# A change to a kernel

A Trainium2 kernel in Tile for eight cores. Each change is traced through the code before it is run; then its result is given, and at the end why.

## The inputs

From the reference program:

~~~python
D_MODEL = 1024
BATCH = 1
SEQ = 2048
DEPTH = 1
N_MEM = 256
RMS_EPS = 1e-6
RG_HEADS = 8
RG_HEAD_DIM = 64
RG_W = RG_HEADS * RG_HEAD_DIM
CONV_WIDTH = 4
LRU_C = 8.0
DA_HEADS = 4
DA_HEAD_DIM = 64
DA_V_DIM = 2 * DA_HEAD_DIM
DA_W = DA_HEADS * DA_V_DIM
LAYER_INDEX = 1
LAMBDA_INIT = 0.8 - 0.6 * math.exp(-0.3 * (LAYER_INDEX - 1))
Q_BLOCK = 128
XA_HEADS = 4
XA_HEAD_DIM = 128
XA_W = XA_HEADS * XA_HEAD_DIM
D_MIX = RG_W + DA_W + XA_W
IN_SPLITS = [RG_W, RG_W,
             DA_HEADS * 2 * DA_HEAD_DIM, DA_HEADS * 2 * DA_HEAD_DIM,
             DA_W, DA_W,
             XA_W, XA_W]
D_IN = sum(IN_SPLITS)
kernel_name = "hymba_style_rglru_diffattn_memxattn_layer"
_first_inputs = setup_float32
_narrow_inputs = setup_float32
~~~

The reference program's inputs, by name, type and shape, before any split over the cores:

~~~text
x: bfloat16 [1, 2048, 1024]
mem: bfloat16 [1, 256, 1024]
g_pre: bfloat16 [1024]
g_mem: bfloat16 [1024]
w_in: bfloat16 [1024, 4096]
w_mem_kv: bfloat16 [1024, 1024]
conv_w: bfloat16 [4, 512]
conv_b: bfloat16 [512]
w_rg_a: bfloat16 [8, 64, 64]
b_rg_a: bfloat16 [512]
w_rg_x: bfloat16 [8, 64, 64]
b_rg_x: bfloat16 [512]
lru_lambda: bfloat16 [512]
lambda_q1: bfloat16 [64]
lambda_k1: bfloat16 [64]
lambda_q2: bfloat16 [64]
lambda_k2: bfloat16 [64]
g_subln: bfloat16 [128]
w_out: bfloat16 [1536, 1024]
g_post: bfloat16 [1024]
~~~

## The kernel

This version passes the check below.

~~~python
import math
import ml_dtypes
import numpy as np
from concourse import bass, mybir
from concourse.replica_groups import get_cc_xor_peer_info
F32 = mybir.dt.float32
BF = mybir.dt.bfloat16
I32 = mybir.dt.int32
AF = mybir.ActivationFunctionType
OP = mybir.AluOpType
AX = mybir.AxisListType
ET = mybir.EngineType
POOL = ET.Pool
LAMBDA_INIT = 0.8 - 0.6 * math.exp(-0.3 * 0)
EPS = 1e-6
RGX, RGG, DQ, DK, DV, DG, XQ, XG = range(8)
SAFE_PROD = (8.0 * 60.0) ** 2
NEG = -1e30
def input_shard_spec():
    return {}
def kernel(tc, ins, outs):
    from contextlib import ExitStack
    nc = tc.nc
    out = outs[0]
    x, mem = ins["x"], ins["mem"]
    sp, act, dve, pe, pool = nc.sync, nc.scalar, nc.vector, nc.tensor, nc.gpsimd
    pid = nc.partition_id()
    h = pid // 2
    j = pid % 2
    ident_np = np.eye(128, dtype=np.float32)
    tri_np = np.triu(np.ones((128, 128), dtype=np.float32))
    neg_np = (1.0 - np.tril(np.ones((128, 128), dtype=np.float32))) * NEG
    cbf = nc.inline_tensor(np.concatenate([ident_np, tri_np, neg_np], axis=1).astype(ml_dtypes.bfloat16), name="cbf_tab")
    jt = np.zeros((8, 128, 4), dtype=np.float32)
    for r in range(8):
        jt[r, :, 0] = r % 2
        jt[r, :, 1] = 1 - r % 2
        jt[r, :, 2] = (1 - r % 2) * NEG
    jtab = nc.inline_tensor(jt, name="j_tab")
    with ExitStack() as es:
        big = es.enter_context(tc.sbuf_pool(name="big", bufs=1))
        wk = es.enter_context(tc.sbuf_pool(name="wk", bufs=2))
        def T(shape, dt, name):
            return big.tile(shape, dt, name=name)
        k_par = [T([128, 1024], BF, f"k_par{m}") for m in range(2)]
        v_par = T([128, 8, 130], BF, "v_par")
        tail_par = T([128, 8, 4], BF, "tail_par")
        carr = T([128, 2, 16], F32, "carr")
        kmax = T([128, 2, 2], F32, "kmax")
        yRA = T([128, 2, 4, 2, 128], BF, "yRA")
        yRD = [T([128, 4, 128], BF, f"yRD{c}") for c in range(2)]
        G = [T([128, 8, 1024], BF, f"G{c}") for c in range(2)]
        consts = T([128, 384], BF, "consts")
        ident, tri, negm = consts[:, 0:128], consts[:, 128:256], consts[:, 256:384]
        jv = T([128, 4], F32, "jv")
        w = T([128, 8, 8, 128], BF, "w")
        wkv = T([128, 8, 2, 128], BF, "wkv")
        wo = T([128, 12, 1024], BF, "wo")
        prow_g = T([16, 128], BF, "prow_g")
        prow = T([16, 128], BF, "prow")
        lamr = T([128, 4, 64], BF, "lamr")
        wga = T([128, 128], BF, "wga")
        wgx = T([128, 128], BF, "wgx")
        gpost = T([128, 1024], BF, "gpost")
        xres = T([128, 2, 1024], BF, "xres")
        early_cm = tc.sbuf_pool(name="early", bufs=1)
        early = early_cm.__enter__()
        xn = early.tile([128, 8, 1024], BF, name="xn")
        memn = T([128, 2, 1024], BF, "memn")
        xv = x[0].rearrange("(i j p) d -> p j i d", j=2, p=128)
        wv = ins["w_in"].rearrange("(k p) (g h f) -> p k h g f", p=128, g=8, h=4)
        def load_x(q):
            sp.dma_start(out=xn[:, 2 * q : 2 * q + 2, :], in_=xv[:, bass.ds(j, 1), 2 * q : 2 * q + 2, :].rearrange("p a i d -> p (a i) d"))
        def load_w(g):
            sp.dma_start(out=w[:, :, g, :], in_=wv[:, :, bass.ds(h, 1), g, :].rearrange("p k a f -> p k (a f)"))
        act.dma_start(out=consts[:], in_=cbf[:, :])
        act.dma_start(out=prow_g[0:8, :], in_=ins["g_pre"].rearrange("(k p) -> k p", p=128))
        act.dma_start(out=prow_g[8:16, :], in_=ins["g_mem"].rearrange("(k p) -> k p", p=128))
        wkvv = ins["w_mem_kv"].rearrange("(k p) (g h f) -> p k h g f", p=128, g=2, h=4)
        load_x(0)
        load_x(1)
        load_x(2)
        load_w(RGX)
        load_x(3)
        for g in (DK, DV, DQ):
            load_w(g)
        sp.dma_start(out=memn[:], in_=mem[0].rearrange("(b p) d -> p b d", p=128))
        for g in range(2):
            sp.dma_start(out=wkv[:, :, g, :], in_=wkvv[:, :, bass.ds(h, 1), g, :].rearrange("p k a f -> p k (a f)"))
        for g in (XQ, RGG, DG, XG):
            load_w(g)
        wov = ins["w_out"].rearrange("(k p) d -> p k d", p=128)
        xr = x[0].rearrange("(c h j p) d -> p c h j d", c=2, h=4, j=2)
        xr4 = x[0].rearrange("(t a j b p) d -> t p a j b d", t=4, a=2, j=2, b=2)
        def load_wo(k):
            pool.memset(wo[0:1, k, 0:1], 0.0)
            sp.dma_start(out=wo[:, k : k + 2, :], in_=wov[:, k : k + 2, :])
        def load_post():
            pool.memset(gpost[0:1, 0:1], 0.0)
            sp.dma_start(out=gpost[:], in_=ins["g_post"].rearrange("(a f) -> a f", a=1).broadcast_to([128, 1024]))
            sp.dma_start(out=xres[:, 0, :], in_=xr[:, 0, bass.ds(h, 1), bass.ds(j, 1), :].rearrange("p a b d -> p (a b d)"))
            for t in (2, 3):
                src = xr4[t, :, bass.ds(pid // 4, 1), bass.ds(j, 1), bass.ds(h % 2, 1), :].rearrange("p a j b d -> p (a j b d)")
                sp.dma_start(out=xres[64 * t - 128 : 64 * t - 64, 1, :], in_=src)
        pool.dma_start(out=jv[:], in_=jtab[bass.ds(pid, 1), :, :].rearrange("a p f -> (a p) f"))
        pool.memset(prow[:], 0.0)
        pool.dma_start(out=prow[0:4, :], in_=ins["conv_w"][:, bass.ds(h * 128, 128)])
        for n, nm in enumerate(["conv_b", "b_rg_a", "b_rg_x", "lru_lambda"]):
            pool.dma_start(out=prow[4 + n : 5 + n, :], in_=ins[nm].rearrange("(a f) -> a f", a=1)[:, bass.ds(h * 128, 128)])
        pool.dma_start(out=prow[8:9, :], in_=ins["g_subln"].rearrange("(a f) -> a f", a=1))
        pool.memset(wga[:], 0.0)
        pool.memset(wgx[:], 0.0)
        for t, nm in ((wga, "w_rg_a"), (wgx, "w_rg_x")):
            for e in range(2):
                pool.dma_start(out=t[64 * e : 64 * e + 64, 64 * e : 64 * e + 64], in_=ins[nm][bass.ds(h * 2 + e, 1), :, :].rearrange("a p f -> (a p) f"))
        for n, nm in enumerate(["lambda_q1", "lambda_k1", "lambda_q2", "lambda_k2"]):
            pool.dma_start(out=lamr[:, n, :], in_=ins[nm].rearrange("(a f) -> a f", a=1).broadcast_to([128, 64]))
        eps_c = T([128, 1], F32, "eps_c")
        dve.memset(eps_c[:], EPS)
        c16 = T([128, 1], F32, "c16")
        dve.memset(c16[:], 0.0625)
        ind = T([128, 4], BF, "ind")
        dve.memset(ind[:], 0.0)
        dve.memset(ind[0:64, 0:1], 1.0)
        dve.memset(ind[64:128, 1:2], 1.0)
        dve.memset(ind[:, 2:3], 0.5 ** 0.5)
        ones3 = T([3, 1], BF, "ones3")
        dve.memset(ones3[:], 1.0)
        psS = es.enter_context(tc.psum_pool(name="psS", bufs=4))
        psO = es.enter_context(tc.psum_pool(name="psO", bufs=1))
        slots = {"n": 0, "all": True}
        def stile(dt=F32, n=512):
            slots["n"] += 1
            if slots["all"] and slots["n"] % 2:
                return psO.tile([128, n], dt, name="s_ps", tag=f"o{slots['n'] // 2 % 4}")
            return psS.tile([128, n], dt, name="s_ps", tag="s")
        hnT = T([128, 8, 1024], BF, "hnT")
        memT = T([128, 8, 256], BF, "memT")
        k_own = [T([128, 1024], BF, f"k_own{m}") for m in range(2)]
        v_own = T([128, 8, 130], BF, "v_own")
        tail_own = T([128, 8, 4], BF, "tail_own")
        qz = [T([128, 1024], BF, f"qz{m}") for m in range(2)]
        xqT = T([128, 1024], BF, "xqT")
        kmT = T([128, 256], BF, "kmT")
        vm = T([128, 2, 130], BF, "vm")
        sg = {g: T([128, 1024], BF, f"sg{g}") for g in (RGG, DG, XG)}
        rgx = T([128, 8, 132], BF, "rgx")
        yA = T([128, 2, 4, 2, 128], BF, "yA")
        yD = [T([128, 4, 128], BF, f"yD{c}") for c in range(2)]
        pool.memset(v_own[:, :, 128:130], 1.0)
        pool.memset(vm[:, :, 128:130], 1.0)
        for m in range(2):
            oh = slice(64 - 64 * m, 128 - 64 * m)
            for t in (k_own[m], k_par[m]):
                pool.memset(t[oh, :], 0.0)
                pool.memset(t[64 - 64 * m : 65 - 64 * m, :], 1.0)
        ss = T([128, 16], F32, "ss")
        rst = T([128, 16], F32, "rst")
        pG = T([128, 16], F32, "pG")
        gpre, gmem = pG[:, 0:8], pG[:, 8:16]
        def blk(t, b0, n, f=128):
            return t.rearrange("p (b f) -> p b f", f=f)[:, b0 : b0 + n, :]
        def rsqrt_mean(o, s, n):
            act.activation(o, s, AF.Ln, scale=1.0 / n, bias=eps_c[:])
            act.activation(o, o, AF.Exp, scale=-0.5)
        def norm_stats(src, blks, base, late=False):
            hb = []
            for n, b in enumerate(blks):
                sq = wk.tile([128, 1024], BF, name="sqk", tag="sqk")
                col = ss[:, base + b : base + b + 1]
                if n % 2 and not late:
                    dve.scalar_tensor_tensor(sq[:], src[:, b, :], 1.0, src[:, b, :], OP.mult, OP.mult, accum_out=col)
                else:
                    act.activation(sq[:], src[:, b, :], AF.Square, accum_out=col)
                if n % 2:
                    rsqrt_mean(rst[:, base + b - 1 : base + b + 1], ss[:, base + b - 1 : base + b + 1], 1024)
                    for bb in (b - 1, b):
                        t = src[:, bb, :] if late else early.tile([128, 1024], BF, name="hn", tag="hn", bufs=4)
                        dve.tensor_scalar(t if late else t[:], src[:, bb, :], rst[:, base + bb : base + bb + 1], None, OP.mult)
                        hb.append(t)
            return hb
        def norm_tr(hb, dstT, g, col0, late=False):
            W = len(hb) * 128
            for dk in range(8):
                ps = stile(BF, 1024)
                for b, t in enumerate(hb):
                    pe.transpose(ps[:, b * 128 : b * 128 + 128], t[:, dk * 128 : dk * 128 + 128], ident)
                o = dstT[:, dk, col0 : col0 + W]
                if dk % 2 and not late:
                    act.activation(o, ps[:, 0:W], AF.Copy, scale=g[:, dk : dk + 1])
                else:
                    dve.tensor_scalar(o, ps[:, 0:W], g[:, dk : dk + 1], None, OP.mult)
        def projT(g, hf):
            ps = stile()
            for dk in range(8):
                pe.matmul(ps[:], w[:, dk, g, :], hnT[:, dk, hf * 512 : hf * 512 + 512], start=dk == 0, stop=dk == 7)
            return ps
        def gate_half(g, hf, ps=None):
            ps = ps or projT(g, hf)
            th = wk.tile([128, 512], BF, name="th", tag="th")
            act.activation(th[:], ps[:], AF.Tanh, scale=0.5)
            dve.scalar_tensor_tensor(sg[g][:, hf * 512 : hf * 512 + 512], th[:], 1.0, ps[:], OP.add, OP.mult)
        def gate(g):
            for hf in range(2):
                gate_half(g, hf)
        def proj_k(hf):
            cs = slice(hf * 512, hf * 512 + 512)
            ps = projT(DK, hf)
            act.copy(k_own[0][0:64, cs], ps[0:64, :])
            dve.tensor_copy(k_own[1][64:128, cs], ps[64:128, :])
        def proj_v(hf):
            ps = stile()
            for b in range(4):
                for dk in range(8):
                    pe.matmul(ps[:, b * 128 : b * 128 + 128], hnT[:, dk, (4 * hf + b) * 128 : (4 * hf + b) * 128 + 128], w[:, dk, DV, :], start=dk == 0, stop=dk == 7)
            dve.tensor_copy(v_own[:, 4 * hf : 4 * hf + 4, 0:128], blk(ps[:], 0, 4))
        def proj_x(hf):
            ps = projT(RGX, hf)
            act.copy(rgx[:, 4 * hf : 4 * hf + 4, 4:132], blk(ps[:], 0, 4))
            act.copy(tail_own[:, 4 * hf : 4 * hf + 4, :], blk(ps[:], 0, 4)[:, :, 124:128])
        es.enter_context(tc.manual_schedule())
        act.preload_act_table_set("natural_log_exp_and_others")
        pps = stile(BF, 1024)
        pe.transpose(pps[:, 0:16], prow_g[:], ident[0:16, 0:16])
        dve.tensor_copy(pG[:], pps[:, 0:16])
        hb = norm_stats(xn, (0, 1, 2, 3), 0)
        norm_tr(hb, hnT, gpre, 0)
        hb = norm_stats(xn, (4, 5, 6, 7), 0)
        proj_x(0)
        proj_k(0)
        norm_tr(hb, hnT, gpre, 512)
        early_cm.__exit__(None, None, None)
        rgp = es.enter_context(tc.sbuf_pool(name="rgp", bufs=1, reuse_waits="tile"))
        def R(shape, dt, name):
            return rgp.tile(shape, dt, name=name)
        proj_x(1)
        with tc.collective(
            replica_groups=[list(range(8))],
            shared_outs=[k_par[0][:], k_par[1][:], v_par[:], tail_par[:], carr[:], kmax[:], yRA[:], yRD[0][:], yRD[1][:], G[0][:], G[1][:]],
            sems=11,
        ) as cc:
            s_t, s_kv, s_c, s_a, s_y0, s_y1, s_y2, s_g0, s_g1, s_g2, s_g3 = cc.sems
            s_y = (s_y0, s_y1, s_y2)
            def arms():
                for arm in tc.SwitchCoreId([POOL], n=256):
                    def peer(x, arm=arm):
                        p = get_cc_xor_peer_info(arm.logical, x, node_id_4=arm.node_id_4)
                        return p, bin(p.peer_dma_mask).count("1")
                    yield arm, arm.logical % 8, peer
            def send(p, dst, src, sem):
                cc.remote_dma(dst, src, remote_sem=sem, pid=p.peer_pid, routing_id=p.peer_routing_id, dma_engine_mask=p.peer_dma_mask)
            for arm, me, peer in arms():
                p, n = peer(1)
                send(p, tail_par[:], tail_own[:], s_t)
                cc.wait_inc(s_t, n, acquire=[tail_par[:]])
            for m in range(2):
                pool.memset(qz[m][64 - 64 * m : 128 - 64 * m, :], 0.0)
            pT = T([128, 16], F32, "pT")
            pps = stile(BF, 1024)
            pe.transpose(pps[:, 0:16], prow[:], ident[0:16, 0:16])
            dve.tensor_copy(pT[:], pps[:, 0:16])
            cw = pT[:, 0:4]
            cb, ba, bx, lrl, gsub = (pT[:, 4 + n : 5 + n] for n in range(5))
            drv = T([128, 8], F32, "drv")
            ba2, bx2, m4sp, m512sp, gs4, lamn, m8sp = (drv[:, n : n + 1] for n in range(7))
            dve.tensor_scalar(ba2, ba, 0.5, None, OP.mult)
            dve.tensor_scalar(bx2, bx, 0.5, None, OP.mult)
            sp1 = T([128, 4], F32, "sp1")
            dve.tensor_scalar(sp1[:, 2:3], lrl, -1.0, 0.0, OP.mult, OP.max)
            dve.scalar_tensor_tensor(sp1[:, 0:1], sp1[:, 2:3], 2.0, lrl, OP.mult, OP.add)
            act.activation(sp1[:, 1:2], sp1[:, 0:1], AF.Exp, scale=-1.0)
            act.activation(sp1[:, 1:2], sp1[:, 1:2], AF.Ln, bias=1.0)
            dve.tensor_add(sp1[:, 3:4], sp1[:, 1:2], sp1[:, 2:3])
            dve.tensor_scalar(m4sp, sp1[:, 3:4], -4.0, None, OP.mult)
            dve.tensor_scalar(m8sp, sp1[:, 3:4], -8.0, None, OP.mult)
            dve.tensor_scalar(m512sp, sp1[:, 3:4], -512.0, None, OP.mult)
            dve.tensor_scalar(gs4, gsub, 0.5 * (1.0 - LAMBDA_INIT), None, OP.mult)
            lp = T([128, 2, 64], F32, "lp")
            ls = T([128, 2], F32, "ls")
            for n in range(2):
                dve.tensor_mul(lp[:, n, :], lamr[:, 2 * n, :], lamr[:, 2 * n + 1, :])
            dve.tensor_reduce(ls[:], lp[:], AX.X, OP.add)
            act.activation(ls[:], ls[:], AF.Exp)
            dve.tensor_sub(lamn, ls[:, 1:2], ls[:, 0:1])
            dve.tensor_scalar(lamn, lamn, -LAMBDA_INIT, None, OP.add)
            proj_k(1)
            tps = T([128, 9, 4], BF, "tps")
            dve.memset(tps[:, 0, :], 0.0)
            dve.tensor_copy(tps[:, 1:9, :], tail_par[:])
            hal = T([128, 8, 4], F32, "hal")
            dve.tensor_scalar(hal[:], tps[:, 0:8, :], jv[:, 1:2], None, OP.mult)
            dve.scalar_tensor_tensor(rgx[:, :, 0:4], tps[:, 1:9, :], jv[:, 0:1], hal[:], OP.mult, OP.add)
            xc = R([128, 8, 128], F32, "xc")
            xcb = R([128, 1024], BF, "xcb")
            dve.tensor_scalar(xc[:], rgx[:, :, 4:132], cw[:, 3:4], cb, OP.mult, OP.add)
            for k in (2, 1, 0):
                o = xc[:] if k else blk(xcb[:], 0, 8)
                dve.scalar_tensor_tensor(o, rgx[:, :, 1 + k : 129 + k], cw[:, k : k + 1], xc[:], OP.mult, OP.add)
            bq = T([128, 8], F32, "bq")
            nk = T([128, 8], F32, "nk")
            def norms2(pair, col):
                sk = wk.tile([128, 1024], BF, name="sqk", tag="sqk")
                for m in range(2):
                    hr = slice(64 * m, 64 * m + 64)
                    pool.tensor_mul(sk[hr, :], pair[m][hr, :], pair[m][hr, :])
                def mm():
                    ps = stile()
                    for b in range(8):
                        pe.matmul(ps[:, 2 * b : 2 * b + 2], sk[:, b * 128 : b * 128 + 128], ind[:, 0:2], start=True, stop=True)
                    dve.tensor_reduce(col, ps[:, 0:16].rearrange("p (b m) -> p m b", m=2), AX.X, OP.max)
                return mm
            def norms1(src, n, col):
                sk = wk.tile([128, 1024], BF, name="sqk", tag="sqk")
                pool.tensor_mul(sk[:, 0 : 128 * n], src, src)
                def mm():
                    ps = stile()
                    for b in range(n):
                        pe.matmul(ps[:, b : b + 1], sk[:, b * 128 : b * 128 + 128], ind[:, 2:3], start=True, stop=True)
                    dve.tensor_reduce(col, ps[:, 0:n], AX.X, OP.max)
                return mm
            mm_k = norms2(k_own, kmax[:, 0, :])
            hb = norm_stats(memn, (0, 1), 8, True)
            proj_v(0)
            proj_v(1)
            def proj_q(hf):
                ps = projT(DQ, hf)
                act.copy(qz[0][0:64, hf * 512 : hf * 512 + 512], ps[0:64, :])
                dve.tensor_copy(qz[1][64:128, hf * 512 : hf * 512 + 512], ps[64:128, :])
            proj_q(0)
            mm_k()
            load_wo(0)
            for arm, me, peer in arms():
                p, n = peer(1)
                for m in range(2):
                    hr = slice(64 * m, 64 * m + 64)
                    send(p, k_par[m][hr, :], k_own[m][hr, :], s_kv)
                send(p, v_par[:], v_own[:], s_kv)
                send(p, kmax[:, 1, :], kmax[:, 0, :], s_kv)
            proj_q(1)
            mm_q = norms2(qz, bq[:, 0:2])
            load_wo(2)
            cown = T([128, 16], F32, "cown")
            def rg_gate(wg, b2, th):
                for hf in range(2):
                    ps = stile()
                    pe.matmul(ps[:], wg[:], xcb[:, hf * 512 : hf * 512 + 512], start=True, stop=True)
                    act.activation(th[:, hf * 512 : hf * 512 + 512], ps[:], AF.Tanh, scale=0.5, bias=b2)
            thr = R([128, 1024], F32, "thr")
            thi = R([128, 1024], BF, "thi")
            a = R([128, 8, 128], F32, "a")
            a2 = R([128, 1024], F32, "a2")
            u = R([128, 8, 128], F32, "u")
            hs = xc[:].rearrange("p b f -> p (b f)")
            af, uf = a[:].rearrange("p b f -> p (b f)"), u[:].rearrange("p b f -> p (b f)")
            rg_gate(wga, ba2, thr)
            rg_gate(wgx, bx2, thi)
            dve.scalar_tensor_tensor(uf, thi[:], 1.0, xcb[:], OP.add, OP.mult)
            act.activation(a2[:], thr[:], AF.Exp, scale=m8sp, bias=m8sp)
            act.preload_act_table_set("natural_log_exp_and_others")
            dve.tensor_scalar(a2[:], a2[:], 1.0 - 2.0 ** -24, None, OP.min)
            act.activation(a2[:], a2[:], AF.Ln, scale=-0.0625, bias=c16[:])
            act.activation(a2[:], a2[:], AF.Exp, scale=0.5)
            act.activation(af, thr[:], AF.Exp, scale=m4sp, bias=m4sp)
            dve.tensor_reduce(cown[:, 0:8], blk(thr[:], 0, 8), AX.X, OP.add)
            act.activation(cown[:, 0:8], cown[:, 0:8], AF.Exp, scale=m4sp, bias=m512sp)
            for hf in range(2):
                ps = projT(XQ, hf)
                dve.tensor_copy(xqT[:, hf * 512 : hf * 512 + 512], ps[:])
            mm_x = norms1(xqT[:], 8, bq[:, 2:3])
            mm_q()
            norm_tr(hb, memT, gmem, 0, True)
            ps = stile()
            for dk in range(8):
                pe.matmul(ps[:, 0:256], wkv[:, dk, 0, :], memT[:, dk, :], start=dk == 0, stop=dk == 7)
            act.copy(kmT[:], ps[:, 0:256])
            ps = stile()
            for b in range(2):
                for dk in range(8):
                    pe.matmul(ps[:, b * 128 : b * 128 + 128], memT[:, dk, b * 128 : b * 128 + 128], wkv[:, dk, 1, :], start=dk == 0, stop=dk == 7)
            act.copy(vm[:, :, 0:128], blk(ps[:], 0, 2))
            mm_m = norms1(kmT[:], 2, nk[:, 2:3])
            for arm, me, peer in arms():
                cc.wait_inc(s_kv, 4 * peer(1)[1], acquire=[k_par[0][:], k_par[1][:], v_par[:], kmax[:, 1, :]])
            kx = T([3, 4], F32, "kx")
            kok = T([3, 1], BF, "kok")
            flag = T([1, 1], I32, "flag")
            def flag_maxima():
                dve.tensor_max(nk[:, 0:2], kmax[:, 0, :], kmax[:, 1, :])
                kqb = T([128, 2, 32], BF, "kqb")
                dve.memset(kqb[:], 0.0)
                dve.tensor_copy(kqb[:, 0, 0:3], nk[:, 0:3])
                dve.tensor_copy(kqb[:, 1, 0:3], bq[:, 0:3])
                tp = stile(BF, 1024)
                for n in range(2):
                    pe.transpose(tp[0:32, n * 128 : n * 128 + 128], kqb[:, n, :], ident)
                return tp
            def flag_check(tp):
                dve.tensor_reduce(kx[:, 0:2], tp[0:3, 0:256].rearrange("p (n f) -> p n f", f=128), AX.X, OP.max)
                dve.tensor_mul(kx[:, 2:3], kx[:, 0:1], kx[:, 1:2])
                dve.tensor_scalar(kok[:], kx[:, 2:3], SAFE_PROD, None, OP.is_lt)
                ps = stile()
                pe.matmul(ps[0:1, 0:1], ones3[:], kok[:], start=True, stop=True)
                act.copy(flag[:], ps[0:1, 0:1])
            def yA_parts(c, t):
                if c == 0:
                    return [(yA[:, 0, :, t, :], 0, 4, 128)]
                return [(yA[:, 1, :, t, 64 * e : 64 * e + 64], 8 + 4 * e, 4, 64) for e in range(2)]
            def rg_carry():
                cseq = T([128, 2, 8, 2], F32, "cseq")
                for k in range(2):
                    dve.tensor_copy(cseq[:, k, :, :], carr[:, :, 8 * k : 8 * k + 8].rearrange("p j b -> p b j"))
                cst = T([128, 18], F32, "cst")
                dve.memset(cst[:, 0:1], 0.0)
                dve.tensor_tensor_scan(cst[:, 1:17], cseq[:, 0, :, :].rearrange("p b j -> p (b j)"), cseq[:, 1, :, :].rearrange("p b j -> p (b j)"), 0.0, OP.mult, OP.add)
                cin = T([128, 8, 1], F32, "cin")
                cs2 = cst[:].rearrange("p (b j) -> p b j", j=2)
                dve.tensor_scalar(cin[:], cs2[:, 0:8, 0:1], jv[:, 1:2], None, OP.mult)
                dve.scalar_tensor_tensor(cin[:], cs2[:, 0:8, 1:2], jv[:, 0:1], cin[:], OP.mult, OP.add)
                dve.tensor_mul(cin[:], cin[:], a0[:])
                dve.tensor_add(u[:, :, 0:1], u[:, :, 0:1], cin[:])
            def rg_finish():
                dve.tensor_tensor_scan(hs, af, uf, 0.0, OP.mult, OP.add)
            def rg_gated():
                for o, lo, n, f in yA_parts(0, 0) + yA_parts(1, 0):
                    pool.tensor_mul(o, blk(hs, lo, n, f), blk(sg[RGG][:], lo, n, f))
            XS = 128.0 ** -0.5
            PX = [[T([128, 512], BF, f"PX{c}{m}") for m in range(2)] for c in range(2)]
            def xattn_parts(c):
                P = PX[c]
                ox = wk.tile([128, 4, 128], BF, name="ox", tag="ox")
                def probs():
                    for m in range(2):
                        ps = stile()
                        pe.matmul(ps[:], kmT[:, m * 128 : m * 128 + 128], xqT[:, c * 512 : c * 512 + 512], start=True, stop=True)
                        act.activation(P[m][:], ps[:], AF.Exp, scale=XS)
                def probs_safe():
                    for q in range(4):
                        ps = stile()
                        pe.matmul(ps[:, 0:256], xqT[:, c * 512 + q * 128 : c * 512 + q * 128 + 128], kmT[:], start=True, stop=True)
                        mx = wk.tile([128, 1], F32, name="mx", tag="mx")
                        dve.tensor_reduce(mx[:], ps[:, 0:256], AX.X, OP.max)
                        dve.tensor_scalar(mx[:], mx[:], -XS, None, OP.mult)
                        pq = wk.tile([128, 256], BF, name="pq", tag="pq")
                        act.activation(pq[:], ps[:, 0:256], AF.Exp, scale=XS, bias=mx[:])
                        pt = stile(BF, 1024)
                        for m in range(2):
                            pe.transpose(pt[:, m * 128 : m * 128 + 128], pq[:, m * 128 : m * 128 + 128], ident)
                        for m in range(2):
                            dve.tensor_copy(P[m][:, q * 128 : q * 128 + 128], pt[:, m * 128 : m * 128 + 128])
                def weighted():
                    for qq in range(2):
                        o = stile()
                        for q in range(2):
                            for m in range(2):
                                pe.matmul(o[:, q * 129 : q * 129 + 129], P[m][:, (2 * qq + q) * 128 : (2 * qq + q) * 128 + 128], vm[:, m, 0:129], start=m == 0, stop=m == 1)
                        rx = wk.tile([128, 2], F32, name="rx", tag="rx")
                        dve.reciprocal(rx[:], o[:, 0:258].rearrange("p (q f) -> p q f", f=129)[:, :, 128])
                        o3 = o[:, 0:258].rearrange("p (q f) -> p q f", f=129)[:, :, 0:128]
                        dve.tensor_mul(ox[:, 2 * qq : 2 * qq + 2, :], o3, rx[:].unsqueeze(2).broadcast_to([128, 2, 128]))
                def gated():
                    tp = stile(BF, 1024)
                    for q in range(4):
                        pe.transpose(tp[:, q * 128 : q * 128 + 128], ox[:, q, :], ident)
                    for o, lo, n, f in yA_parts(c, 1):
                        dve.scalar_tensor_tensor(o, blk(tp[:], lo - c * (512 // f), n, f), 0.5, blk(sg[XG][:], lo, n, f), OP.mult, OP.mult)
                return probs, probs_safe, weighted, gated
            xa = [xattn_parts(c) for c in range(2)]
            mm_x()
            dve.tensor_mul(uf, uf, a2[:])
            mm_m()
            tp = flag_maxima()
            ps = projT(RGG, 0)
            flag_check(tp)
            a0 = T([128, 8, 1], F32, "a0")
            dve.tensor_copy(a0[:], a[:, :, 0:1])
            dve.memset(a[:, :, 0:1], 0.0)
            dve.tensor_tensor_scan(hs, af, uf, 0.0, OP.mult, OP.add)
            dve.tensor_copy(cown[:, 8:16], blk(hs, 0, 8)[:, :, 127])
            for arm, me, peer in arms():
                tot = 0
                for xx in (0, 1):
                    p, n = peer(xx)
                    send(p, carr[:, me % 2, :], cown[:], s_c)
                    tot += n
                cc.wait_inc(s_c, tot, acquire=[carr[:]])
            for k in (8, 10, 4, 6):
                load_wo(k)
            load_post()
            gate_half(RGG, 0, ps)
            gate_half(RGG, 1)
            xa[0][0]()
            xa[1][0]()
            fv = nc.values_load(flag[:], engines=[ET.PE, ET.Activation, ET.DVE], min_val=0, max_val=3)
            with tc.If(fv < 3):
                for c in range(2):
                    xa[c][1]()
                for m in range(2):
                    row = 64 - 64 * m
                    zt = wk.tile([128, 1024], BF, name="zt", tag="sqk")
                    dve.memset(zt[:], 0.0)
                    for b in range(8):
                        mx4 = wk.tile([128, 8], F32, name="mx4", tag="mx4")
                        dve.memset(mx4[:], NEG)
                        for s, kk in ((0, k_own[m]), (1, k_par[m])):
                            for g0 in range(0, b + 1, 4):
                                nb = min(4, b + 1 - g0)
                                ps = stile()
                                pe.matmul(ps[:, 0 : nb * 128], qz[m][:, b * 128 : b * 128 + 128], kk[:, g0 * 128 : (g0 + nb) * 128], start=True, stop=True)
                                full = nb if g0 + nb <= b else nb - 1
                                slot = 4 * s + 2 * (g0 // 4)
                                if full:
                                    dve.tensor_reduce(mx4[:, slot : slot + 1], ps[:, 0 : full * 128], AX.X, OP.max)
                                if full < nb:
                                    dg = wk.tile([128, 128], F32, name="dg", tag="dg")
                                    pd = ps[:, full * 128 : full * 128 + 128]
                                    if s == 0:
                                        dve.tensor_add(dg[:], pd, negm)
                                    else:
                                        dve.tensor_scalar(dg[:], pd, jv[:, 2:3], None, OP.add)
                                    dve.tensor_reduce(mx4[:, slot + 1 : slot + 2], dg[:], AX.X, OP.max)
                        mm = wk.tile([128, 1], F32, name="mm", tag="mm")
                        dve.tensor_reduce(mm[:], mx4[:], AX.X, OP.max)
                        dve.tensor_scalar(zt[:, b * 128 + row : b * 128 + row + 1], mm[:], -1.0, None, OP.mult)
                    tp = stile(BF, 1024)
                    for b in range(8):
                        pe.transpose(tp[:, b * 128 : b * 128 + 128], zt[:, b * 128 : b * 128 + 128], ident)
                    dve.tensor_copy(qz[m][row : row + 1, :], tp[row : row + 1, :])
            slots["all"] = False
            oT = blk(thr[:], 0, 8)
            ob = blk(xcb[:], 0, 8)
            s1 = T([128, 16], F32, "s1")
            def combine(q, O):
                last = q >= 6
                r = wk.tile([128, 2], F32, name="r", tag="r")
                t = wk.tile([128, 128], F32, name="t", tag="t")
                osq = wk.tile([128, 128], F32, name="osq", tag="osq")
                o = oT[:, q, :]
                dve.reciprocal(r[:], O[:, 0:258].rearrange("p (q f) -> p q f", f=129)[:, :, 128])
                if last:
                    act.activation(t[:], O[:, 0:128], AF.Copy, scale=r[:, 0:1])
                else:
                    dve.tensor_scalar(t[:], O[:, 0:128], r[:, 0:1], None, OP.mult)
                dve.tensor_scalar(r[:, 1:2], r[:, 1:2], lamn, None, OP.mult)
                dve.scalar_tensor_tensor(o, O[:, 129:257], r[:, 1:2], t[:], OP.mult, OP.add)
                if last:
                    act.activation(osq[:], o, AF.Square, accum_out=s1[:, q : q + 1])
                else:
                    dve.scalar_tensor_tensor(osq[:], o, 1.0, o, OP.mult, OP.mult, accum_out=s1[:, q : q + 1])
            def norm(q0, n):
                rsqrt_mean(s1[:, 8 + q0 : 8 + q0 + n], s1[:, q0 : q0 + n], 128)
                for q in range(q0, q0 + n):
                    dve.tensor_scalar(ob[:, q, :], oT[:, q, :], s1[:, 8 + q : 9 + q], None, OP.mult)
            def gated(q0, n):
                tp = stile(BF, 1024)
                for q in range(n):
                    pe.transpose(tp[:, q * 128 : q * 128 + 128], ob[:, q0 + q, :], ident)
                dve.scalar_tensor_tensor(yD[q0 // 4][:, q0 % 4 : q0 % 4 + n, :], blk(tp[:], 0, n), gs4, blk(sg[DG][:], q0, n), OP.mult, OP.mult)
            def scores(t, i, s):
                off = max(i - 2 * t, 0) * 128
                W = 256 - off
                kk = k_own if s == 0 else k_par
                P = wk.tile([128, 512], BF, name="P1", tag="P1", bufs=8)
                S = stile()
                for m in range(2):
                    pe.matmul(S[:, m * W : m * W + W], kk[m][:, i * 128 : i * 128 + 128], qz[m][:, t * 256 + off : t * 256 + 256], start=True, stop=True)
                act.activation(P[:, 0 : 2 * W], S[:, 0 : 2 * W], AF.Exp, scale=0.125)
                if i >= 2 * t:
                    d = P[:, 0 : 2 * W].rearrange("p (m w) -> p m w", m=2)[:, :, 0:128]
                    if s == 0:
                        (pool if t < 2 else dve).tensor_mul(d, d, tri.unsqueeze(1).broadcast_to([128, 2, 128]))
                    else:
                        (pool if t < 2 else dve).tensor_scalar(d, d, jv[:, 0:1], None, OP.mult)
                return P
            def values(t, O, i, s, P):
                v = v_own if s == 0 else v_par
                q0 = max(i - 2 * t, 0)
                W = 256 - 128 * q0
                for q in range(q0, 2):
                    for m in range(2):
                        lo = m * W + (q - q0) * 128
                        pe.matmul(O[q][:, m * 129 : m * 129 + 129], P[:, lo : lo + 128], v[:, i, 0:129], start=i == 0 and s == 0 and m == 0, stop=i == 2 * t + q and s == 1, skip_group_check=True)
            AHEAD = 6
            NORM_LAG, GATE_LAG = 3, 6
            def dattn(extra, after):
                units = [(t, i, s) for t in range(4) for i in range(2 * t + 2) for s in (0, 1)]
                events = [(at, n, f) for n, (at, f) in enumerate(extra)]
                Ps, Os = {}, {}
                total = len(units) + AHEAD
                for n in range(total):
                    if n < len(units):
                        Ps[n] = scores(*units[n])
                    for _, _, f in sorted((e for e in events if e[0] == n), key=lambda e: e[1]):
                        f()
                    p = n - AHEAD
                    if p >= 0:
                        t, i, s = units[p]
                        if t not in Os:
                            Os[t] = [psO.tile([128, 512], F32, name=f"o{q}", tag=f"o{2 * (t % 2) + q}") for q in range(2)]
                        values(t, Os[t], i, s, Ps.pop(p))
                        if s == 1 and i >= 2 * t:
                            combine(i, Os[t][i - 2 * t])
                            if i % 2 and t:
                                q0, nq = ((0, 4), (4, 2), (6, 2))[t - 1]
                                events += [
                                    (n + NORM_LAG, len(events), lambda q0=q0, nq=nq: norm(q0, nq)),
                                    (n + GATE_LAG, len(events) + 1, lambda q0=q0, nq=nq: gated(q0, nq)),
                                    (n + GATE_LAG, len(events) + 2, lambda t=t: after(t)),
                                ]
                for _, _, f in sorted((e for e in events if e[0] >= total), key=lambda e: (e[0], e[1])):
                    f()
            def exchange_A():
                for arm, me, peer in arms():
                    for c in range(2):
                        for hx in range(4):
                            p, n = peer(2 * hx)
                            send(p, yRA[:, c, me // 2, :, :], yA[:, c, (me // 2) ^ hx, :, :], s_a)
                    cc.wait_inc(s_a, 2 * sum(peer(2 * hx)[1] for hx in range(4)), acquire=[yRA[:]])
            def exchange(k):
                for arm, me, peer in arms():
                    for hx in range(4):
                        p, n = peer(2 * hx)
                        hh = (me // 2) ^ hx
                        if k == 0:
                            send(p, yRD[0][:, me // 2, :], yD[0][:, hh, :], s_y[0])
                        else:
                            e = k - 1
                            send(p, yRD[1][:, me // 2, 64 * e : 64 * e + 64], yD[1][:, 2 * e + hh // 2, 64 * (hh % 2) : 64 * (hh % 2) + 64], s_y[k])
            def received(k, peer):
                dst = yRD[0][:] if k == 0 else yRD[1][:, :, 64 * k - 64 : 64 * k]
                cc.wait_inc(s_y[k], sum(peer(2 * hx)[1] for hx in range(4)), acquire=[dst])
            def outproj_A(c, hf, ps, types=(0, 1)):
                for t in types:
                    for hh in range(4):
                        pe.matmul(ps[:], yRA[:, c, hh, t, :], wo[:, 8 * t + hh, hf * 512 : hf * 512 + 512], start=t + hh == 0, stop=False, skip_group_check=True)
            def outproj_D(k, hf, ps):
                pr = RANGES[k]
                for hh in range(4):
                    pe.matmul(ps[pr, :], yRD[min(k, 1)][:, hh, pr], wo[:, 4 + hh, hf * 512 : hf * 512 + 512], start=False, stop=hh == 3, skip_group_check=True)
            RANGES = (slice(0, 128), slice(0, 64), slice(64, 128))
            t1s = [wk.tile([128, 1024], BF, name="t1", tag="sqk") for _ in range(2)]
            ov0 = out[0].rearrange("(c r p) d -> c p r d", c=2, r=8)
            ov1 = out[0].rearrange("(t r p) d -> t p r d", t=4, r=8)
            class Finish:
                def __init__(self, k):
                    self.k, self.c, self.pr = k, min(k, 1), RANGES[k]
                    self.sy = wk.tile([128, 4], F32, name="sy", tag="sy", bufs=3)
                    self.t1 = t1s[self.c]
                    self.y = [None, None]
                def square(self, hf, ps):
                    sq = wk.tile([128, 512], BF, name="sq", tag="sq")
                    y = wk.tile([128, 512], F32, name="yg", tag="yg")
                    act.activation(sq[self.pr, :], ps[self.pr, :], AF.Square, accum_out=self.sy[self.pr, hf : hf + 1])
                    if hf:
                        self.total()
                    dve.tensor_mul(y[self.pr, :], ps[self.pr, :], gpost[self.pr, hf * 512 : hf * 512 + 512])
                    self.y[hf] = y
                def total(self):
                    sy = self.sy[self.pr, :]
                    dve.tensor_add(sy[:, 2:3], sy[:, 0:1], sy[:, 1:2])
                def scale(self):
                    sy = self.sy[self.pr, :]
                    act.activation(sy[:, 3:4], sy[:, 2:3], AF.Ln, scale=1.0 / 1024, bias=eps_c[self.pr, :])
                    act.activation(sy[:, 3:4], sy[:, 3:4], AF.Exp, scale=-0.5)
                def emit(self, hf):
                    pr, t1 = self.pr, self.t1
                    cs = slice(hf * 512, hf * 512 + 512)
                    dve.scalar_tensor_tensor(t1[pr, cs], self.y[hf][pr, :], self.sy[pr, 3:4], xres[pr, self.c, cs], OP.mult, OP.add)
                def gather(self, p, me, hf, sem):
                    cs = slice(hf * 512, hf * 512 + 512)
                    slot = me if self.k == 0 else me // 4 * 4 + me % 2 * 2 + me // 2 % 2
                    send(p, G[self.c][self.pr, slot, cs], self.t1[self.pr, cs], sem)
                def gathered(self, peer, me, hfs, sem):
                    if me == 0:
                        cs = slice(hfs[0] * 512, hfs[-1] * 512 + 512)
                        cc.wait_inc(sem, len(hfs) * sum(peer(xx)[1] for xx in range(8)), acquire=[G[self.c][self.pr, :, cs]])
                def store(self, cols, ranks=slice(0, 8), eng=sp):
                    src = G[self.c][self.pr, ranks, cols]
                    dst = ov1[self.k + 1] if self.k else ov0[0]
                    eng.dma_start(out=dst[:, ranks, cols], in_=src, cond=pid == 0)
            f = [Finish(k) for k in range(3)]
            cur = {}
            extra = []
            def burst0(hf, part):
                if part == 0:
                    cur[hf] = stile()
                if part < 2:
                    outproj_A(0, hf, cur[hf], (part,))
                else:
                    outproj_D(0, hf, cur[hf])
                    f[0].square(hf, cur[hf])
            def send0():
                for arm, me, peer in arms():
                    p, n = peer(me)
                    for hf in range(2):
                        f[0].gather(p, me, hf, s_g0)
                    received(1, peer)
                    f[0].gathered(peer, me, (0, 1), s_g0)
                f[0].store(slice(0, 1024), slice(0, 4))
            def send1():
                for arm, me, peer in arms():
                    p, n = peer(me)
                    for hf in range(2):
                        f[1].gather(p, me, hf, s_g1)
            tok = T([1, 64], F32, "tok")
            tok2 = T([1, 64], F32, "tok2")
            def after(t):
                exchange(t - 1)
                if t == 1:
                    for arm, me, peer in arms():
                        received(0, peer)
            extra += [
                (0, lambda: gate_half(XG, 0)),
                (1, xa[0][2]),
                (2, lambda: gate_half(XG, 1)),
                (3, xa[1][2]),
                (4, lambda: gate_half(DG, 0)),
                (6, lambda: gate_half(DG, 1)),
                (6, lambda: act.preload_act_table_set("natural_log_exp_and_others")),
                (7, rg_carry),
                (8, rg_finish),
                (9, xa[0][3]),
                (11, xa[1][3]),
                (12, rg_gated),
                (12, exchange_A),
            ]
            for hf in range(2):
                for part in range(3):
                    extra.append((26 + 3 * hf + part, lambda hf=hf, part=part: burst0(hf, part)))
            extra += [(33, f[0].scale), (34, lambda: f[0].emit(0)), (35, lambda: f[0].emit(1)), (36, send0)]
            pp = [None, None]
            def tail_A(hf):
                pp[hf] = psO.tile([128, 512], F32, name="pp", tag=f"o{hf}")
                outproj_A(1, hf, pp[hf])
            extra.append((47, lambda: tail_A(0)))
            dattn(extra, after)
            pool.memset(tok[:], 0.0)
            sp.dma_start(out=tok2[:], in_=tok[:])
            f[0].store(slice(0, 1024), slice(4, 8))
            tail_A(1)
            for hf in range(2):
                outproj_D(1, hf, pp[hf])
                f[1].square(hf, pp[hf])
            f[1].scale()
            f[1].emit(0)
            f[1].emit(1)
            for arm, me, peer in arms():
                received(2, peer)
            send1()
            for hf in range(2):
                outproj_D(2, hf, pp[hf])
                f[2].square(hf, pp[hf])
            f[2].scale()
            for arm, me, peer in arms():
                f[1].gathered(peer, me, (0, 1), s_g1)
            f[1].store(slice(0, 1024))
            for hf, sem in ((0, s_g2), (1, s_g3)):
                f[2].emit(hf)
                for arm, me, peer in arms():
                    p, n = peer(me)
                    f[2].gather(p, me, hf, sem)
                    f[2].gathered(peer, me, (hf,), sem)
                f[2].store(slice(hf * 512, hf * 512 + 512))
~~~

## The check

Each version is built for the chip and then run in the instruction-level simulator with its race detector on. The run must end, and the outputs must be finite and agree with the reference within bounds. A version can fail by a data race, a semaphore race, a deadlock, NaN or inf, wrong values, a read of memory that it has not written, or a refusal by the build. The simulator fills memory that was never written with NaN and refuses most reads of bytes that still belong to an earlier tile. Tile gives a tile its slot at its first write; tiles of one tag take their slots in the order in which the code first writes them, while other ready work may be reordered; a deadlock over slots is found when the kernel is built.

## Change 1, to the kernel above

~~~diff
--- before.py
+++ after.py
@@ -354,20 +354,20 @@
             af, uf = a[:].rearrange("p b f -> p (b f)"), u[:].rearrange("p b f -> p (b f)")
             rg_gate(wga, ba2, thr)
             rg_gate(wgx, bx2, thi)
+            act.activation(a2[:], thr[:], AF.Exp, scale=m8sp, bias=m8sp)
             dve.scalar_tensor_tensor(uf, thi[:], 1.0, xcb[:], OP.add, OP.mult)
-            act.activation(a2[:], thr[:], AF.Exp, scale=m8sp, bias=m8sp)
+            dve.tensor_reduce(cown[:, 0:8], blk(thr[:], 0, 8), AX.X, OP.add)
+            dve.tensor_scalar(a2[:], a2[:], 1.0 - 2.0 ** -24, None, OP.min)
+            gate(RGG)
             act.preload_act_table_set("natural_log_exp_and_others")
-            dve.tensor_scalar(a2[:], a2[:], 1.0 - 2.0 ** -24, None, OP.min)
             act.activation(a2[:], a2[:], AF.Ln, scale=-0.0625, bias=c16[:])
             act.activation(a2[:], a2[:], AF.Exp, scale=0.5)
             act.activation(af, thr[:], AF.Exp, scale=m4sp, bias=m4sp)
-            dve.tensor_reduce(cown[:, 0:8], blk(thr[:], 0, 8), AX.X, OP.add)
             act.activation(cown[:, 0:8], cown[:, 0:8], AF.Exp, scale=m4sp, bias=m512sp)
             for hf in range(2):
                 ps = projT(XQ, hf)
                 dve.tensor_copy(xqT[:, hf * 512 : hf * 512 + 512], ps[:])
             mm_x = norms1(xqT[:], 8, bq[:, 2:3])
-            mm_q()
             norm_tr(hb, memT, gmem, 0, True)
             ps = stile()
             for dk in range(8):
@@ -405,6 +405,7 @@
                 if c == 0:
                     return [(yA[:, 0, :, t, :], 0, 4, 128)]
                 return [(yA[:, 1, :, t, 64 * e : 64 * e + 64], 8 + 4 * e, 4, 64) for e in range(2)]
+            a0 = T([128, 8, 1], F32, "a0")
             def rg_carry():
                 cseq = T([128, 2, 8, 2], F32, "cseq")
                 for k in range(2):
@@ -465,31 +466,30 @@
                         dve.scalar_tensor_tensor(o, blk(tp[:], lo - c * (512 // f), n, f), 0.5, blk(sg[XG][:], lo, n, f), OP.mult, OP.mult)
                 return probs, probs_safe, weighted, gated
             xa = [xattn_parts(c) for c in range(2)]
+            mm_q()
             mm_x()
-            dve.tensor_mul(uf, uf, a2[:])
             mm_m()
             tp = flag_maxima()
-            ps = projT(RGG, 0)
-            flag_check(tp)
-            a0 = T([128, 8, 1], F32, "a0")
-            dve.tensor_copy(a0[:], a[:, :, 0:1])
-            dve.memset(a[:, :, 0:1], 0.0)
-            dve.tensor_tensor_scan(hs, af, uf, 0.0, OP.mult, OP.add)
-            dve.tensor_copy(cown[:, 8:16], blk(hs, 0, 8)[:, :, 127])
-            for arm, me, peer in arms():
-                tot = 0
-                for xx in (0, 1):
-                    p, n = peer(xx)
-                    send(p, carr[:, me % 2, :], cown[:], s_c)
-                    tot += n
-                cc.wait_inc(s_c, tot, acquire=[carr[:]])
-            for k in (8, 10, 4, 6):
-                load_wo(k)
-            load_post()
-            gate_half(RGG, 0, ps)
-            gate_half(RGG, 1)
+            dve.tensor_mul(uf, uf, a2[:])
             xa[0][0]()
             xa[1][0]()
+            flag_check(tp)
+            xg0 = projT(XG, 0)
+            def rg_local():
+                dve.tensor_copy(a0[:], a[:, :, 0:1])
+                dve.memset(a[:, :, 0:1], 0.0)
+                dve.tensor_tensor_scan(hs, af, uf, 0.0, OP.mult, OP.add)
+                dve.tensor_copy(cown[:, 8:16], blk(hs, 0, 8)[:, :, 127])
+                for arm, me, peer in arms():
+                    tot = 0
+                    for xx in (0, 1):
+                        p, n = peer(xx)
+                        send(p, carr[:, me % 2, :], cown[:], s_c)
+                        tot += n
+                    cc.wait_inc(s_c, tot, acquire=[carr[:]])
+                for k in (8, 10, 4, 6):
+                    load_wo(k)
+                load_post()
             fv = nc.values_load(flag[:], engines=[ET.PE, ET.Activation, ET.DVE], min_val=0, max_val=3)
             with tc.If(fv < 3):
                 for c in range(2):
@@ -567,9 +567,9 @@
                 if i >= 2 * t:
                     d = P[:, 0 : 2 * W].rearrange("p (m w) -> p m w", m=2)[:, :, 0:128]
                     if s == 0:
-                        (pool if t < 2 else dve).tensor_mul(d, d, tri.unsqueeze(1).broadcast_to([128, 2, 128]))
+                        (pool if t == 1 else dve).tensor_mul(d, d, tri.unsqueeze(1).broadcast_to([128, 2, 128]))
                     else:
-                        (pool if t < 2 else dve).tensor_scalar(d, d, jv[:, 0:1], None, OP.mult)
+                        (pool if t == 1 else dve).tensor_scalar(d, d, jv[:, 0:1], None, OP.mult)
                 return P
             def values(t, O, i, s, P):
                 v = v_own if s == 0 else v_par
@@ -709,17 +709,18 @@
                     for arm, me, peer in arms():
                         received(0, peer)
             extra += [
-                (0, lambda: gate_half(XG, 0)),
+                (0, lambda: gate_half(XG, 0, xg0)),
+                (0, rg_local),
                 (1, xa[0][2]),
                 (2, lambda: gate_half(XG, 1)),
                 (3, xa[1][2]),
                 (4, lambda: gate_half(DG, 0)),
                 (6, lambda: gate_half(DG, 1)),
                 (6, lambda: act.preload_act_table_set("natural_log_exp_and_others")),
-                (7, rg_carry),
+                (7, xa[0][3]),
+                (8, rg_carry),
                 (8, rg_finish),
-                (9, xa[0][3]),
-                (11, xa[1][3]),
+                (9, xa[1][3]),
                 (12, rg_gated),
                 (12, exchange_A),
             ]
~~~

### Trace

1. Hunks in order.
 - RG gates: the `a2` Exp moves ahead of `uf`. The `cown` reduce and the min move earlier. `gate(RGG)` is added (two `stile`, tag `th`, `sg[RGG]`). `mm_q()` leaves this place.
 - `a0 = T(...)` moves above `rg_carry`.
 - Flag section: `mm_q()` now stands before `mm_x()`. The `uf` multiply follows `mm_m`/`flag_maxima`. The `probs` calls precede `flag_check(tp)`. `xg0 = projT(XG, 0)` is new and sits before the `tc.If`. The local scan, the carry exchange on `s_c`, and the `wo` and `gpost` loads become `rg_local`.
 - Masks: for t = 0 they move from pool to dve.
 - Events: `gate_half(XG, 0, xg0)` and `rg_local` run at 0; `xa[0][3]`, `rg_carry`, `rg_finish` and `xa[1][3]` shift to 7, 8, 8, 9.

2. RG maths. `a2` is written from `thr` by the Exp, then goes through the min, Ln(-0.0625 * a2 + c16) and Exp(0.5), in the same order as before. The `cown[:, 0:8]` reduce reads `thr`, whose two halves `rg_gate` wrote; its Exp follows. `gate(RGG)` reads `w[:, :, RGG, :]`, loaded by `load_w(RGG)`, and `hnT`, complete by then. `sg[RGG]` is now written once, in this place, since the later `gate_half(RGG, ...)` calls are gone. `rg_gated` reads it at event 12. This closes.

3. `rg_local` and its readers. `a0` is written in `rg_local` at event 0 and read in `rg_carry` at event 8. `carr` is acquired in `rg_local` by `cc.wait_inc(s_c, tot, acquire=[carr[:]])` and copied in `rg_carry`. `uf` is multiplied by `a2` before the If, and the scan in `rg_local` follows it. `hs` is `xc`, and `xcb` is no longer needed in its old sense. `ob` aliases `xcb` and `oT` aliases `thr`; they are first written in `combine(0, ...)` at a later event, after the last reads of `thr` (the `af` Exp and the `cown` reduce) and of `xcb` (`uf`). Nothing is read early.

4. `load_wo` and `load_post` now issue at event 0. The first reader of `wo` is `outproj_A` at event 26, and of `gpost` it is `f[0].square` at event 31. The dependencies are on the tiles `wo`, `gpost` and `xres`. These loads close.

5. Masks on dve: `dve.tensor_mul(d, d, tri...)` has SBUF operands starting at partition 0 throughout, and `jv[:, 0:1]` is F32 with one value per partition. This is the form already written for t of 2 and above, and start quadrants match, as the Trainium skill (VectorE) asks. Legal.

6. Is there room for the sums tiles of tag `sqk`? The pool `wk` has `bufs=2`. Order of first writes from `sk` of k to `sk` of m: `sk` of k; two `sq` of `norm_stats(memn, ...)`; `sk` of q (`mm_q = norms2(qz, ...)`); `sk` of x (`norms1(xqT[:], 8, ...)`); `sk` of m (`mm_m = norms1(kmT[:], 2, ...)`).
 Before the change, `mm_q()` ran between the x and m allocations, so q was released before m's `pool.tensor_mul(sk[:, 0 : 128 * n], src, src)`. After the change, q and x are both unread when m's write is traced, since `mm_q()` and `mm_x()` stand below it. Three tiles are live on two slots at that point of the code.

7. Does step 6 form a cycle? m's pool multiply waits for the matmuls of `mm_q`. Those need `sk` of q, `ind` and a PSUM slot. In PE order they follow matmuls and transposes, those of `norm_tr`, `kmT` and `vm` among them, none of which reads `sk` of m. So a schedule exists if the blocked pool instruction may wait while PE work further down the code is placed. Pool's next step, `cc.wait_inc(s_kv, ...)`, waits behind it, and `flag_maxima` is below `mm_q`. Whether `tc.manual_schedule()` lets a first write wait for a release traced later is not shown. Thus this is a possible slot deadlock, not a certain one.

8. Where does `xg0` live, and for how long? `stile` increments `slots["n"]`; an odd value takes psO tag `o{n // 2 % 4}`, and psO has `bufs=1`. The count is run by hand:
 - `prow_g` 1; `norm_tr` 2-9; `proj_x(0)` 10; `proj_k(0)` 11; `norm_tr` 12-19; `proj_x(1)` 20.
 - `prow` 21; `proj_k(1)` 22; `proj_v` 23, 24; `proj_q(0)` 25; `mm_k` 26; `proj_q(1)` 27.
 - `rg_gate` 28-31; `gate(RGG)` 32, 33; XQ 34, 35; mem `norm_tr` 36-43; `kmT` 44; `vm` 45.
 - `mm_q` 46; `mm_x` 47; `mm_m` 48; `flag_maxima` 49; `probs` 50-53; `flag_check` 54; `xg0` 55.
 55 is odd and 55 // 2 % 4 = 27 % 4 = 3, so `xg0` holds tag `o3`, the only slot of that tag. The earlier `o3` tile is n = 47 (`mm_x`), already read by its reduce, so `xg0` itself obtains the slot.

9. `tp` at n = 49 has tag `o0` (24 % 4). The next `o0` is n = 57, after `flag_check(tp)` has read it; 51 and 53 are `o1` and `o2`. The `probs` calls placed between do not block `tp`.

10. Who next needs `o3`? Inside `with tc.If(fv < 3)`, `probs_safe` for c = 0 calls `stile` twice per q: 56 (psS) and 57 (`o0`), 58 and 59 (`o1`), 60 and 61 (`o2`), 62 and 63. At q = 3 the transposed tile `pt` is n = 63, and 63 // 2 % 4 = 31 % 4 = 3: tag `o3`. More follow at 71, 79 and onward.
 The release of `xg0` depends on its last reader, `gate_half(XG, 0, xg0)`, in `extra` at event 0, traced by `dattn` after the whole If (its Tanh on act and its multiply on dve). So `pt` inside the If waits for instructions placed after the If.

11. Can the reader slip in earlier? The If is scheduled as one discrete unit, so the reads cannot be interleaved into it, and the code puts them behind it. ACT and DVE also execute the If body: the P copies `dve.tensor_copy(P[m]..., pt...)` need `pt`, and the DVE multiply of `gate_half` stands behind them. The cycle is: `pt` write, then `xg0` release, then DVE after the If, then the DVE copy of `pt`. Tag `o3` has one buffer, so no other slot serves. The slot allocation must be settled at the build even if the branch is never taken at run time.
 In the version before, the tile held over `flag_check` was `projT(RGG, 0)`, and `gate_half(RGG, 0, ps)` read it before the If, so no PSUM tile crossed the branch.

12. After the If, `slots["all"]` is False; `Os[1]` uses `o2` and `o3` after event 0, so that side closes. `scores` at event 0 takes psS slots only.

13. Weighing: the `o3` tile held across the If (steps 8 to 11) is met on every schedule that keeps code order around the branch. The `sqk` crowding (steps 6 and 7) points at the same kind of failure, less surely. No wrong value or unwritten read was found. The forecast is a slot deadlock found when the kernel is built.

Verdict before the run: it deadlocks (chance of passing: 6 in 100).

### Result

The version deadlocked.

~~~text
concourse.bass_interp.DeadlockException: Deadlock detected!
Tile s_ps_2627 (needed by I-2583, BassTileConditionalBlock from kernel.py::494) is waiting for a slot of tag 'o3' of pool 'psO' (bufs=1); all of that tag's slots are held by s_ps_2562.
If the tiles on a line above must be live at the same time, raise bufs= for their tag or give some of them another tag.
Core 0, ins I-3026, InstMatmult from kernel.py::565 deadlocked waiting for instruction I-2847, InstTensorCopy from kernel.py::527 to complete in instruction I-3026
Core 0, ins I-3026, InstMatmult from kernel.py::565 deadlocked waiting for instruction I-2583, BassTileConditionalBlock from kernel.py::494 to start in instruction I-3026
Core 0, ins I-3026, InstMatmult from kernel.py::565 deadlocked waiting for instruction I-2998, InstMatmult from kernel.py::508 to start in instruction I-3026
Core 0, ins I-3027, InstMatmult from kernel.py::565 deadlocked waiting for instruction I-3015, InstTensorCopy from kernel.py::527 to complete in instruction I-3027
Core 0, ins I-3027, InstMatmult from kernel.py::565 deadlocked waiting for instruction I-2998, InstMatmult from kernel.py::508 to start in instruction I-3027
Core 0, ins I-3027, InstMatmult from kernel.py::565 deadlocked waiting for instruction I-3026, InstMatmult from kernel.py::565 to start in instruction I-3027
Core 0, ins I-3028, InstActivation from kernel.py::566 deadlocked waiting for instruction I-3026, InstMatmult from kernel.py::565 to complete in instruction I-3028
Core 0, ins I-3028, InstActivation from kernel.py::566 deadlocked waiting for instruction I-3027, InstMatmult from kernel.py::565 to complete in instruction I-3028
Core 0, ins I-3028, InstActivation from kernel.py::566 deadlocked waiting for instruction I-2583, BassTileConditionalBlock from kernel.py::494 to start in instruction I-3028
Core 0, ins I-3028, InstActivation from kernel.py::566 deadlocked waiting f
~~~

## Trying a fix

Steps 8, 10 and 11 found this fault. The waiting tile s_ps_2627 is likely their `pt`, needed by conditional block I-2583, and s_ps_2562, which holds the one slot of `o3`, is likely `xg0`. This repair keeps `xg0` off single-slot tags across the branch; `psS` has four slots.

~~~diff
--- before.py
+++ after.py
@@ -475,5 +475,7 @@
             xa[1][0]()
             flag_check(tp)
+            slots["all"] = False
             xg0 = projT(XG, 0)
+            slots["all"] = True
             def rg_local():
                 dve.tensor_copy(a0[:], a[:, :, 0:1])
~~~

`xg0` now takes one of four `s` slots. Three stay free inside the branch, where each `s` tile is read before many more are needed, and every `o` tag is free there. The count stays 55, so later tags do not move. The gate after the branch frees the slot before the score tiles need all four. The `sqk` crowding of steps 6 and 7 is not among the waiting tiles printed, though the message is cut; some risk remains there and in the moved carry exchange. Chance of passing: 85 in 100.

The patched version deadlocked.

~~~text
concourse.bass_interp.DeadlockException: Deadlock detected!
Tile s_ps_2584 (needed by I-2583, BassTileConditionalBlock from kernel.py::496) is waiting for a slot of tag 's' of pool 'psS' (bufs=4); only 1 of that tag's slots is held (by s_ps_2562), but this control-flow block can't start until as many are free as its body uses.
If the tiles on a line above must be live at the same time, raise bufs= for their tag or give some of them another tag.
Core 0, ins I-3026, InstMatmult from kernel.py::567 deadlocked waiting for instruction I-2847, InstTensorCopy from kernel.py::529 to complete in instruction I-3026
Core 0, ins I-3026, InstMatmult from kernel.py::567 deadlocked waiting for instruction I-2583, BassTileConditionalBlock from kernel.py::496 to start in instruction I-3026
[cut]
~~~

### A second try, on top of the first

The first cause holds, but its patch fell short: `xg0` left `o3`, and the same hold now shows on tag `s`. The message says that s_ps_2584, needed by block I-2583, waits while only s_ps_2562 holds a slot of `s`; the block cannot start until as many are free as its body uses. The body opens far more than four `s` tiles, so it likely uses all four, and three free slots are not enough. s_ps_2562 is likely `xg0`: its reader `gate_half(XG, 0, xg0)` still stands at event 0, behind the branch. Another tag of which the body uses all slots only moves the wait. The repair here supplies the last read before `tc.If`, as the passing version did for `projT(RGG, 0)`. The projection stays where the change put it, and the two `slots` lines go. The message is cut.

~~~diff
--- before.py
+++ after.py
@@ -475,7 +475,6 @@
             xa[1][0]()
             flag_check(tp)
-            slots["all"] = False
             xg0 = projT(XG, 0)
-            slots["all"] = True
+            gate_half(XG, 0, xg0)
             def rg_local():
                 dve.tensor_copy(a0[:], a[:, :, 0:1])
@@ -712,5 +711,4 @@
                         received(0, peer)
             extra += [
-                (0, lambda: gate_half(XG, 0, xg0)),
                 (0, rg_local),
                 (1, xa[0][2]),
~~~

`xg0` is read by its Tanh and its multiply before the branch, so `o3` is free when the block starts, and no other PSUM tile is left unread there. `sg[XG]` gets its first half earlier, and its first reader, `xa[0][3]`, comes at event 7. The `th` tile is not used inside the branch. A table change for the Tanh now falls near the branch. The moved carry exchange has not run yet, so a later fault could still show. Chance of passing: 88 in 100.

The patched version passed the check.

The run confirms that reading `xg0` before the branch cures the fault, though the patched version was not run on a chip. It gives up the gate's place: its Tanh and multiply now stand before the `If`. Projecting at event 0, as the first kernel did, would also mend it. No run tested the change's other hunks alone.

## Why change 1 failed

The rule comes from the `If` being scheduled as one discrete unit. It cannot start until each tag has as many free slots as its body takes for tiles that hold none yet, and under `tc.manual_schedule()`, as here, a read placed behind it cannot free a slot for it. This holds for a tag of four slots as for a tag of one. In the first kernel `gate_half(RGG, 0, ps)` read the held tile before the `If`, so no PSUM tile crossed it.

On a chip. The build stops while the instructions are being ordered, so no program exists and nothing reaches a chip.

The trace in hindsight. Steps 8 to 11 decided it, and their counts recount correctly.
 False details:
- Step 1 says that `rg_finish` is among the events that "shift"; it was at 8 and stays at 8.
- Step 3, "first written in `combine(0, ...)`", holds for `oT` only; `ob` is first written in `norm`.
- Step 4 puts the first `gpost` read "at event 31"; `burst0` part 2 for hf = 0 runs `square` at 28.
- Step 7, "`cc.wait_inc(s_kv, ...)`, waits behind it", is loose: it stands behind the multiply in Pool's written order, but that call only declares a count and holds no engine.

Steps 6 and 7 left the `sqk` crowding open. The patched version keeps that order and passed, so it is no slot deadlock.

To carry over. When a change carries a rotating tile, in PSUM or SBUF, across a `tc.If` and reads it only afterwards, count which tag it takes and how many slots of that tag the block's body uses, whichever branch runs. The block starts only when that many are free, those that its own tiles already hold apart, so even a tag with several slots can fall short.
